# A change to a kernel

A Trainium2 kernel in Tile for eight cores. Each change is traced through the code before it is run; then its result is given, and at the end why.

## The inputs

From the reference program:

~~~python
D_MODEL = 1024
BATCH = 1
SEQ = 256
DEPTH = 2
GRID_W = 64
CTX_LEN = 256
NA_HEADS = 8
NA_HEAD_DIM = 64
NA_KH = 8
NA_KW = 16
NA_W = NA_HEADS * NA_HEAD_DIM
MLA_HEADS = 8
MLA_NOPE = 64
MLA_ROPE = 32
MLA_V = 64
MLA_Q_LORA = 256
MLA_KV_LORA = 128
MLA_OUT_W = MLA_HEADS * MLA_V
ROPE_THETA = 10000.0
Q_BLOCK = 128
MIX_W = NA_W + MLA_OUT_W
IN_COLS = 3 * NA_W + MLA_Q_LORA + MLA_KV_LORA + MLA_ROPE
SPLITS = [NA_W, 2 * NA_W, 3 * NA_W, 3 * NA_W + MLA_Q_LORA, 3 * NA_W + MLA_Q_LORA + MLA_KV_LORA]
POOL_WINDOWS = (2, 4, 8, 16)
POOL_GROUPS = len(POOL_WINDOWS)
POOL_GROUP = D_MODEL // POOL_GROUPS
FFN_DIM = 2816
N_EXPERTS = 8
TOP_K = 2
EXPERT_DIM = 3584
N_ATTN_LAYERS = (DEPTH + 1) // 2
N_POOL_LAYERS = DEPTH // 2
DEEPNORM_ALPHA = (2 * DEPTH) ** 0.25
DEEPNORM_BETA = (8 * DEPTH) ** -0.25
LN_EPS = 1e-5
RMS_EPS = 1e-6
kernel_name = 'hybrid_na_mla_pool_moe_trunk'
~~~

The reference program's inputs, by name, type and shape, before any split over the cores:

~~~text
x: bfloat16 [1, 256, 1024]
c: bfloat16 [1, 1024]
ctx: bfloat16 [1, 256, 1024]
c_ctx: bfloat16 [1024]
mod_w: bfloat16 [2, 1024, 6144]
mod_b: bfloat16 [2, 6144]
ln1_g: bfloat16 [2, 1024]
ln1_b: bfloat16 [2, 1024]
ln2_g: bfloat16 [2, 1024]
ln2_b: bfloat16 [2, 1024]
attn_w_in: bfloat16 [1, 1024, 1952]
na_rel_bias: bfloat16 [1, 8, 15, 31]
mla_q_norm: bfloat16 [1, 256]
mla_w_q_up: bfloat16 [1, 256, 768]
mla_kv_norm: bfloat16 [1, 128]
mla_w_kv_up: bfloat16 [1, 128, 1024]
attn_w_out: bfloat16 [1, 1024, 1024]
ffn_w_gate: bfloat16 [1, 1024, 2816]
ffn_w_up: bfloat16 [1, 1024, 2816]
ffn_w_down: bfloat16 [1, 2816, 1024]
pool_w: bfloat16 [1, 4, 256, 256]
pool_scale: bfloat16 [1, 1024]
moe_router: bfloat16 [1, 1024, 8]
moe_w_gate: bfloat16 [1, 8, 1024, 3584]
moe_w_up: bfloat16 [1, 8, 1024, 3584]
moe_w_down: bfloat16 [1, 8, 3584, 1024]
~~~

## The kernel

This version passes the check below. Parts that the changes do not touch are left out, as marked.

~~~python
import numpy as np
import ml_dtypes
import concourse.bass as bass
from concourse import mybir
F32 = mybir.dt.float32
BF = mybir.dt.bfloat16
I32 = mybir.dt.int32
U32 = mybir.dt.uint32
ACT = mybir.ActivationFunctionType
ALU = mybir.AluOpType
AX = mybir.AxisListType
ALL = ("core_a", "core_b", "hbm")
GROUPS = [list(range(8))]
ALPHA = 4 ** 0.25
BIG = -1.0e30
def input_shard_spec():
    return {
        "c": (None, ALL),
        "c_ctx": (ALL,),
        "mod_w": (None, ALL, None),
        "na_rel_bias": (None, ALL, None, None),
        "mla_w_q_up": (None, None, ALL),
# ... lines 23 to 30 left out
def _tables():
# ... lines 32 to 43 left out
    tq = np.ones((128, 256), np.float32)
# ... lines 45 to 52 left out
    fold = np.zeros((64, 128), np.float32)
# ... lines 54 to 70 left out
    return tq, tk, fold, mask, cnt
def _norm_t(nc, i, ptiles, sums, pst, sb, ident, pT):
    p = ptiles[i]
    ri = sb([128, 1])
# ... lines 75 to 77 left out
    for kt in range(4):
# ... lines 79 to 84 left out
def kernel(tc, ins, outs):
# ... lines 86 to 89 left out
    tq_d = nc.inline_tensor(tq_np, name="tq")
    tk_d = nc.inline_tensor(tk_np, name="tk")
    fold_d = nc.inline_tensor(fold_np, name="fold")
# ... lines 93 to 95 left out
    with (
# ... lines 97 to 100 left out
        tc.tile_pool(name="ps", bufs=8, space=bass.MemoryType.PSUM) as ps,
        tc.manual_schedule(engines={mybir.EngineType.SP, mybir.EngineType.Activation, mybir.EngineType.DVE, mybir.EngineType.PE}),
    ):
        pid = nc.partition_id()
        uid = [0]
        early = tc.sbuf_pool(name="early", bufs=1)
        wp = early.__enter__()
        cur = [wp]
        def sb(shape, dt=F32, pool=None, name=None):
            uid[0] += 1
            return (pool or cur[0]).tile(shape, dt, name=name or f"t{uid[0]}")
        def pst(shape, dt=F32):
            return ps.tile(shape, dt, name="g")
        mm = nc.tensor.matmul
        def gather(send, pat, recv, alltoall=False, mid=None):
            with tc.collective(replica_groups=GROUPS, shared_outs=[recv], sems=1) as cc:
                (r,) = cc.sems
                kw = {"rearrange": pat} if alltoall else {"repeat": pat}
                inc = cc.remote_dma_broadcast_einops(recv, send, remote_sem=r, **kw)
                if mid is not None:
                    mid()
                cc.wait_inc(r, inc, acquire=[recv])
        def warm(n):
            if n:
                wt = pst([128, 512])
                for _ in range(n):
                    mm(wt[:], lhsT=ones[:], rhs=zer[:], start=True, stop=True)
        ld = nc.sync.dma_start
        nc.scalar.preload_act_table_set("natural_log_exp_and_others")
        cT = sb([128, 2], BF)
        nc.scalar.dma_start(out=cT[:, 0:1], in_=ins["c"].rearrange("a p -> p a"))
        nc.scalar.dma_start(out=cT[:, 1:2], in_=ins["c_ctx"][:].rearrange("(p a) -> p a", a=1))
        m0 = wp.tile([128, 2048], BF, name="m0")
        ld(out=m0[:, 0:1024], in_=ins["mod_w"][0, :, 0:1024])
        ld(out=m0[:, 1024:2048], in_=ins["mod_w"][0, :, 1024:2048])
        xown = wp.tile([64, 1024], BF, name="xown")
        ld(out=xown[0:32, :], in_=ins["x"][0, bass.ds(pid * 32, 32), :])
        ld(out=xown[32:64, :], in_=ins["ctx"][0, bass.ds(pid * 32, 32), :])
        ident = cp.tile([128, 128], BF, name="ident_s")
        prow1 = sb([96, 128], BF)
        ld(out=prow1[:], in_=ins["mod_b"].rearrange("l (k p) -> (l k) p", p=128))
        w_in = ins["attn_w_in"][0].rearrange("(k p) c -> p k c", p=128)
        wlat = wp.tile([128, 8, 416], BF, name="wlat")
        for h in range(2):
            ld(out=wlat[:, 4 * h:4 * h + 4, :], in_=w_in[:, 4 * h:4 * h + 4, 1536:1952])
        steps = []
        wts = {}
        def then(out_, in_):
            width = 4 if out_.dtype == F32 else 2
            us = width * int(np.prod(out_.shape)) / 330e3 * (2 if width * out_.shape[-1] < 512 else 1)
            steps.append((us, out_, in_))
        def release(us, after=None):
            if after is not None:
                jk = sb([1, 1], after.dtype, pool=kp)
                ld(out=jk[:], in_=after)
            while steps and us > 0:
                c, o_, i_ = steps.pop(0)
                ld(out=o_, in_=i_)
                us -= c
        tkt = cp.tile([64, 64], F32, name="tkt")
        then(tkt[:], tk_d[bass.ds(pid, 1), :, :].rearrange("a p f -> p (a f)"))
        fold = cp.tile([64, 128], F32, name="fold_s")
        then(fold[:], fold_d[:])
        m1 = wp.tile([128, 4096], BF, name="m1")
        then(m1[:, 0:1024], ins["mod_w"][0, :, 2048:3072])
        wna = wp.tile([128, 8, 3, 64], BF, name="wna")
        for j in range(3):
            then(wna[:, :, j, :], w_in[:, :, bass.ds(pid * 64 + 512 * j, 64)])
        wq = wp.tile([128, 2, 128], BF, name="wq")
        then(wq[:, :, 0:96], ins["mla_w_q_up"][0].rearrange("(k p) c -> p k c", p=128))
        wkv = wp.tile([128, 128], BF, name="wkv")
        then(wkv[:], ins["mla_w_kv_up"][0])
        tq = cp.tile([128, 256], F32, name="tq_s")
        then(tq[:], tq_d[:])
        namask = cp.tile([128, 2, 256], BF, name="namask_s")
        then(namask[:], mask_d[:])
        nab = wp.tile([128, 2, 256], BF, name="nab")
        rb_ = ins["na_rel_bias"]
        for t in range(2):
            for a_ in range(2):
                src = bass.AP(rb_, (6 - 2 * t + a_) * 31 - 48, [[1, 64], [31, 4], [1, 64]])
                then(nab[64 * a_:64 * a_ + 64, t, :].rearrange("p (a b) -> p a b", a=4), src)
        flip = cp.tile([128, 128], BF, name="flip_s")
        m2 = wp.tile([128, 6144], BF, name="m2")
        for j in range(1, 4):
            then(m1[:, 1024 * j:1024 * j + 1024], ins["mod_w"][0, :, 2048 + 1024 * j:3072 + 1024 * j])
        for j in range(6):
            then(m2[:, 1024 * j:1024 * j + 1024], ins["mod_w"][1, :, 1024 * j:1024 + 1024 * j])
        prow3 = wp.tile([72, 128], BF, name="prow3")
        for i, nm in enumerate(("ln1_g", "ln1_b", "ln2_g", "ln2_b")):
            then(prow3[16 * i:16 * i + 16, :], ins[nm].rearrange("l (k p) -> (l k) p", p=128))
        then(prow3[64:72, :], ins["pool_scale"].rearrange("l (k p) -> (l k) p", p=128))
        wo = bp.tile([128, 1024], BF, name="wo", offset=21504)
        for j in range(2):
            then(wo[64 * j:64 * j + 64, :], ins["attn_w_out"][0, bass.ds(pid * 64 + 512 * j, 64), :])
        fg = bp.tile([128, 8, 352], BF, name="fg", offset=0)
        fu = bp.tile([128, 8, 352], BF, name="fu", offset=5632)
        for h in range(2):
            for w_, nm in ((fg, "ffn_w_gate"), (fu, "ffn_w_up")):
                then(w_[:, 4 * h:4 * h + 4, :], ins[nm][0].rearrange("(k p) c -> p k c", p=128)[:, 4 * h:4 * h + 4, :])
        cnt = cp.tile([128, 128], F32, name="cnt_s")
        then(cnt[:], cnt_d[bass.ds(pid, 1), :, :].rearrange("a p f -> p (a f)"))
        fd = bp.tile([128, 3, 1024], BF, name="fd", offset=11264)
        for t in range(2):
            then(fd[:, t, :], ins["ffn_w_down"][0, 128 * t:128 * t + 128, :])
        then(fd[0:96, 2, :], ins["ffn_w_down"][0, 256:352, :])
        pw = bp.tile([128, 4, 2, 256], BF, name="pw", offset=17408)
        then(pw[:], ins["pool_w"][0].rearrange("g (k p) c -> p g k c", p=128))
        rw = bp.tile([128, 8, 8], BF, name="rw", offset=23552)
        then(rw[:], ins["moe_router"][0].rearrange("(k p) e -> p k e", p=128))
        tri = cp.tile([128, 128], BF, name="tri_s")
        id8 = cp.tile([8, 8], F32, name="id8_s")
        then(id8[:], id8_d[:])
        io8 = cp.tile([128, 8], F32, name="io8_s")
        io256 = cp.tile([128, 256], BF, name="io256_s")
        io512 = cp.tile([128, 512], F32, name="io512_s")
        lnr = cp.tile([128, 2, 128], BF, name="lnr")
        for i, nm in enumerate(("ln2_g", "ln2_b")):
            then(lnr[:, i, :], ins[nm][1:2, bass.ds(pid * 128, 128)].to_broadcast([128, 128]))
        grow, brow = lnr[:, 0, :], lnr[:, 1, :]
        def load_expert(e):
            if e > 5:
                wgu, wd = wts[e - 6]
            elif e == 5:
                wgu = bp.tile([128, 2, 8, 448], BF, name="wgu5", offset=0)
                wd = bp.tile([128, 4, 1024], BF, name="wd5", offset=14336)
            else:
                pool_e = lp if e in (3, 4) else ep
                wgu = pool_e.tile([128, 2, 8, 448], BF, name="wgu")
                wd = pool_e.tile([128, 4, 1024], BF, name="wd")
            wts[e] = (wgu, wd)
            if e in (0, 1, 2, 5):
                (nc.gpsimd if e == 5 else nc.vector).memset(wd[0:64, 3, :], 0.0)
            for i, nm in enumerate(("moe_w_gate", "moe_w_up")):
                src = ins[nm][0, e].rearrange("(k p) c -> p k c", p=128)
                for hf in range(2):
                    then(wgu[:, i, 4 * hf:4 * hf + 4, :], src[:, 4 * hf:4 * hf + 4, :])
            dsrc = ins["moe_w_down"][0, e]
            for t in range(3):
                then(wd[:, t, :], dsrc[128 * t:128 * t + 128, :])
            then(wd[64:128, 3, :], dsrc[384:448, :])
        for e in range(3):
            load_expert(e)
        ones = cp.tile([128, 128], BF, name="ones")
        nc.vector.memset(ones[:], 1.0)
        onesm = cp.tile([128, 3, 128], BF, name="onesm")
        for i, n in enumerate((1024, 256, 128)):
            nc.vector.memset(onesm[:, i, :], 1.0 / n)
        onep = cp.tile([128, 128], BF, name="onep")
# ... lines 250 to 254 left out
        zer = cp.tile([128, 512], BF, name="zer")
        nc.gpsimd.memset(zer[:], 0.0)
        onesf = cp.tile([128, 8], F32, name="onesf")
        nc.vector.memset(onesf[:], 1.0)
        eps6 = cp.tile([128, 1], F32, name="eps6")
        nc.vector.memset(eps6[:], 1e-6)
        eps5 = cp.tile([128, 1], F32, name="eps5")
# ... lines 262 to 283 left out
        release(3.2, after=s4[0:1, 3:4])
# ... lines 285 to 287 left out
        xo = kp.tile([128, 8, 64], BF, name="xo")
# ... lines 289 to 295 left out
        par = sb([128, 72], pool=kp)
        gqk = sb([128, 3])
        def lnp(i, l):
            return par[:, 16 * i + 8 * l:16 * i + 8 * l + 8]
        wkr = wp.tile([128, 8, 64], BF, name="wkr")
# ... lines 301 to 313 left out
        def bc(v, n=32):
            return v.unsqueeze(2).to_broadcast([128, 8, n])
# ... lines 316 to 326 left out
        hT = wp.tile([128, 8, 512], BF, name="hT")
        release(1.2, after=hhi[0:1, 0, 63:64])
# ... lines 329 to 345 left out
        nc.scalar.activation(sq[:, 64:128], pkv, ACT.Square)
        def mod_rest(p_, lo, hi, base=8):
            for b in range(lo, hi):
                wsrc = m1[:, 128 * b:128 * b + 128] if b < 32 else m2[:, 128 * (b - 32):128 * (b - 32) + 128]
                mm(p_[:, b - base, :], lhsT=wsrc, rhs=s4[:], start=True, stop=True)
        def mod_sum(p_, n, dst):
            t_ = sb([128, n], pool=kp)
            nc.scalar.copy(t_[:], p_[:, :, 2])
            nc.vector.tensor_tensor(dst, p_[:, :, 0], t_[:], ALU.add)
        pt2 = pst([128, 4], BF)
        nc.tensor.transpose(pt2[:, 0:3], prow2[:], ident[0:3, 0:3])
        nc.vector.tensor_copy(gqk[:], pt2[:, 0:3])
        prc = pst([128, 8, 4])
        mod_rest(prc, 0, 8, 0)
        pss = pst([128, 96])
        for m in range(2):
# ... lines 362 to 366 left out
        trk = sb([64, 64])
        nc.vector.tensor_tensor(trk[:], pkr, tkt[:], ALU.mult)
        lat = sb([128, 192])
        pfold = pst([128, 64])
        mm(pfold[:], lhsT=fold[:], rhs=trk[:], start=True, stop=True)
        nc.scalar.copy(lat[:, 128:192], pfold[:])
        for m in range(2):
            nc.vector.scalar_tensor_tensor(lat[:, 32 * m:32 * m + 32], pq[m], gqk[:, m:m + 1], rs[:, 0:32], ALU.mult, ALU.mult)
        nc.vector.scalar_tensor_tensor(lat[:, 64:128], pkv, gqk[:, 2:3], rs[:, 32:96], ALU.mult, ALU.mult)
        e2 = sb([128, 384], BF)
        nc.vector.tensor_copy(e2[:, 0:192], lat[:])
        nc.vector.tensor_tensor(e2[:, 192:384], lat[:], e2[:, 0:192], ALU.subtract)
        lg = sb([128, 8, 384], BF)
        warm(6)
        e1c = sb([128, 8])
        mod_sum(prc, 8, e1c[:])
        e1cr = sb([128, 8, 8])
        mvg = sb([128, 8], pool=kp)
        with tc.collective(replica_groups=GROUPS, shared_outs=[hT[:], lg[:], e1cr[:]], sems=3) as cc:
            r0, r1, r2 = cc.sems
            i0 = cc.remote_dma_broadcast_einops(hT[:], hhi[:].rearrange("p k t -> p (k t)"), remote_sem=r0, repeat="R p f -> S p R f")
            i2 = cc.remote_dma_broadcast_einops(e1cr[:], e1c[:], remote_sem=r2, repeat="R p f -> S p R f")
            i1 = cc.remote_dma_broadcast_einops(lg[:], e2[:], remote_sem=r1, repeat="R p f -> S p R f")
            cc.wait_inc(r0, i0, acquire=[hT[:]])
            cc.wait_inc(r1, i1, acquire=[lg[:]])
            cc.wait_inc(r2, i2, acquire=[e1cr[:]])
        release(14.3, after=e2[0:1, 383:384])
        for g in range(2):
            for h in range(2):
                nc.scalar.copy(wq[:, :, 96 + 16 * g + 8 * h:104 + 16 * g + 8 * h],
                                      wq[:, :, 64 + 16 * g + 8 * (1 - h):72 + 16 * g + 8 * (1 - h)])
        pqa = pst([64, 256])
        for k in range(8):
            mm(pqa[:].rearrange("p (r t) -> p r t", r=8), lhsT=wna[:, k, 0, :], rhs=hk[:, k, :, 0:32], start=(k == 0), stop=(k == 7))
        pka = pst([128, 512])
        for s in range(2):
            for k in range(8):
                mm(pka[:, 256 * s:256 * s + 256].rearrange("p (r t) -> p r t", r=8), lhsT=wna[:, k, 1:3, :],
                   rhs=hk[:, k, :, 32 * (1 - s):32 * (1 - s) + 32], start=(k == 0), stop=(k == 7))
        qa = sb([64, 256], BF)
        nc.scalar.mul(qa[:], pqa[:], 0.125)
        ka = sb([64, 512], BF)
        nc.vector.tensor_copy(ka[:], pka[0:64, :])
        vT = sb([128, 512], BF)
        nc.scalar.copy(vT[64:128, :], pka[64:128, :])
        scs = [pst([128, 512]) for _ in range(2)]
        for t in range(2):
            mm(scs[t][:], lhsT=qa[:, 128 * t:128 * t + 128], rhs=ka[:], start=True, stop=False)
            mm(scs[t][:, 256:512], lhsT=flip[:], rhs=nab[:, t, :], start=False, stop=False)
            mm(scs[t][:, 256:512], lhsT=ident[:], rhs=namask[:, t, :], start=False, stop=True)
        pva = pst([128, 4, 64], BF)
        for t in range(4):
            nc.tensor.transpose(pva[:, t, :], vT[64:128, 128 * t:128 * t + 128], ident[64:128, 64:128])
        pT = sb([128, 2, 4, 256], BF)
        va = sb([128, 4, 64], BF)
        vb = sb([128, 4, 64], BF)
        pb = [sb([128, 512], BF) for _ in range(4)]
        nmx = [sb([128, 1]) for _ in range(4)]
        ssum = [sb([128, 1]) for _ in range(4)]
        oT = sb([128, 256], BF, pool=kp)
        def s_max(i):
            nc.vector.tensor_reduce(nmx[i][:], scs[i][:], AX.X, ALU.max, negate=True)
        def s_exp(i):
            nc.scalar.activation(pb[i][:], scs[i][:], ACT.Exp, bias=nmx[i][:], accum_out=ssum[i][:])
        def s_norm(i):
            nc.vector.reciprocal(ssum[i][:], ssum[i][:])
            nc.vector.tensor_scalar(out=pb[i][:], in0=pb[i][:], scalar1=ssum[i][:], scalar2=None, op0=ALU.mult)
        def s_trans(i, eng):
            ptp = pst([128, 4, 128], BF)
            for kt in range(4):
                nc.tensor.transpose(ptp[:, kt, :], pb[i][:, 128 * kt:128 * kt + 128], ident[:])
            dst = pT[:, i // 2, :, 128 * (i % 2):128 * (i % 2) + 128]
            if eng == "act":
                nc.scalar.copy(dst, ptp[:])
            else:
                nc.vector.tensor_copy(dst, ptp[:])
        def s_pv(h):
            v = (va, vb)[h]
            sl = slice(64 * h, 64 * h + 64)
            for kt in range(4):
                mm(po[sl, :], lhsT=v[:, kt, :], rhs=pT[:, h, kt, :], start=(kt == 0), stop=(kt == 3))
        s_max(0)
        s_exp(0)
        s_max(1)
        s_exp(1)
        nc.scalar.copy(va[:], pva[:])
        s_norm(0)
        pqm = pst([128, 256])
        n = 0
        for k in range(2):
            for o in (0, 192):
                mm(pqm[:].rearrange("p (r t) -> p r t", r=8), lhsT=wq[:, k, :], rhs=lg[:, :, o + 32 * k:o + 32 * k + 32],
                   start=(n == 0), stop=(n == 3))
                n += 1
        pkn = pst([64, 512])
        for i, o in enumerate((64, 256)):
            mm(pkn[:].rearrange("p (r t) -> p r t", r=8), lhsT=wkv[:, 0:64], rhs=lg[:, :, o:o + 64], start=(i == 0), stop=(i == 1))
        khi = sb([128, 512], BF)
        klo = sb([128, 512], BF)
        nc.gpsimd.tensor_copy(khi[64:128, :].rearrange("p (r t) -> p r t", r=8), lg[64:128, :, 128:192])
        nc.gpsimd.tensor_copy(klo[64:128, :].rearrange("p (r t) -> p r t", r=8), lg[64:128, :, 320:384])
        nc.scalar.copy(khi[0:64, :], pkn[:])
        qf = sb([128, 256])
        nc.vector.tensor_tensor(qf[:], pqm[:], tq[:], ALU.mult)
        qhi = sb([128, 256], BF)
        nc.vector.tensor_copy(qhi[:], qf[:])
        qlo = sb([128, 256], BF)
        nc.vector.tensor_tensor(qlo[:], qf[:], qhi[:], ALU.subtract)
        nc.vector.tensor_tensor(klo[0:64, :], pkn[:], khi[0:64, :], ALU.subtract)
        scs += [pst([128, 512]) for _ in range(2)]
        for t in range(2):
            sl = slice(128 * t, 128 * t + 128)
            mm(scs[2 + t][:], lhsT=qhi[:, sl], rhs=khi[:], start=True, stop=False)
            mm(scs[2 + t][:], lhsT=qlo[:, sl], rhs=khi[:], start=False, stop=False)
            mm(scs[2 + t][:], lhsT=qhi[:, sl], rhs=klo[:], start=False, stop=True)
        pvb = pst([128, 4, 64])
        for t in range(8):
            b = 64 * (t % 2)
            mm(pvb[b:b + 64, t // 2, :], lhsT=lg[:, t, 64:128], rhs=wkv[:, 64:128], start=True, stop=True)
        po = pst([128, 256])
        s_max(2)
        s_exp(2)
        s_norm(1)
        s_trans(0, "dve")
        s_max(3)
        s_trans(1, "act")
        s_exp(3)
        nc.scalar.copy(vb[:], pvb[:])
        s_norm(2)
        s_pv(0)
        s_trans(2, "dve")
        prm = pst([128, 72, 4])
        mod_rest(prm, 8, 40)
        s_norm(3)
        nc.vector.tensor_reduce(mvg[:], e1cr[:].rearrange("p r f -> p f r"), AX.X, ALU.add)
        nc.vector.tensor_tensor(mvg[:], mvg[:], mb[:, 16:24], ALU.add)
        s_trans(3, "act")
        pt3 = pst([128, 72], BF)
        nc.tensor.transpose(pt3[:], prow3[:], ident[0:72, 0:72])
        nc.vector.tensor_copy(par[:], pt3[:])
        nc.vector.tensor_copy(oT[0:64, :], po[0:64, :])
        s_pv(1)
        nc.vector.tensor_copy(oT[64:128, :], po[64:128, :])
        mv = sb([128, 72], pool=kp)
        e1b = sb([128, 72], pool=kp)
        e1br = sb([128, 8, 72], pool=kp)
        def modv(l, ch):
            if (l, ch) == (0, 2):
                return mvg[:]
            o = ch * 8 - 24 if l == 0 else 24 + ch * 8
            return mv[:, o:o + 8]
        def ytiles():
            return [pst([128, 2, 256]) for _ in range(4)]
        def rs_send(yps, us, gv, extra=False):
            ya = [cur[0].tile([128, 8, 4, 32], BF, name=f"ysend{h}") for h in range(2)]
            yr_ = [cur[0].tile([128, 8, 128], BF, name=f"yrecv{h}") for h in range(2)]
            for b in range(4):
                src = yps[b][:].rearrange("p f (d t) -> p d f t", d=8)
                dst = ya[b // 2][:, :, 2 * (b % 2):2 * (b % 2) + 2, :]
                if b % 2:
                    for f in range(2):
                        nc.scalar.activation(dst[:, :, f, :], src[:, :, f, :], ACT.Copy, scale=gv[:, 2 * b + f:2 * b + f + 1])
                else:
                    nc.vector.tensor_tensor(dst, src, gv[:, 2 * b:2 * b + 2].unsqueeze(1).unsqueeze(3).to_broadcast([128, 8, 2, 32]), ALU.mult)
            if extra:
                mod_sum(prm, 72, e1b[:])
            with tc.collective(replica_groups=GROUPS, shared_outs=[yr_[0][:], yr_[1][:]] + ([e1br[:]] if extra else []), sems=3 if extra else 2) as cc:
                inc = []
                for h in range(2):
                    inc.append(cc.remote_dma_broadcast_einops(yr_[h][:], ya[h][:].rearrange("p d f t -> p d (f t)"), remote_sem=cc.sems[h],
                                                          rearrange="R P S F -> S P R F"))
                if extra:
                    ib = cc.remote_dma_broadcast_einops(e1br[:], e1b[:], remote_sem=cc.sems[2], repeat="R p f -> S p R f")
                for h in range(2):
                    cc.wait_inc(cc.sems[h], inc[h], acquire=[yr_[h][:]])
                if extra:
                    cc.wait_inc(cc.sems[2], ib, acquire=[e1br[:]])
            release(us, after=ya[1][0:1, 0, 0, 0:1])
            return yr_
        def rs_sum(yr_, xa):
            ps_ = [pst([128, 4, 32]) for _ in range(2)]
            for h in range(2):
                for i in range(2):
                    mm(ps_[h][:], lhsT=ident[:], rhs=xa[:, 4 * h:4 * h + 4, i, :], start=(i == 0), stop=False)
            warm(4)
            for h in range(2):
                for r in range(8):
                    mm(ps_[h][:].rearrange("p f t -> p (f t)"), lhsT=ident[:], rhs=yr_[h][:, r, :], start=False, stop=(r == 7))
            return ps_
        def fuse(gain, beta, sc, sh):
            gb = sb([128, 2, 8], pool=kp)
            nc.gpsimd.tensor_tensor(gb[:, 0, :], gain, sc, ALU.mult)
            nc.gpsimd.tensor_tensor(gb[:, 1, :], beta, sc, ALU.mult)
            nc.gpsimd.tensor_tensor(gb[:, 1, :], gb[:, 1, :], sh, ALU.add)
            return gb
        def layernorm(rp, gain, beta, gb, dst, keep):
            r2 = sb([128, 8, 2, 32], BF, name="ln_r2")
            for h in range(2):
                sl = slice(4 * h, 4 * h + 4)
                nc.scalar.activation(r2[:, sl, 1, :], rp[h], ACT.Square)
            for h in range(2):
                sl = slice(4 * h, 4 * h + 4)
                nc.vector.tensor_copy(r2[:, sl, 0, :], rp[h])
            pstat = pst([128, 2, 32])
            for k in range(8):
                mm(pstat[:], lhsT=onesm[:, 0, :], rhs=r2[:, k, :, :], start=(k == 0), stop=(k == 7))
            st = sb([128, 32], name="ln_st")
            nc.scalar.activation(st[:], pstat[:, 0, :], ACT.Square)
            var = sb([128, 32], pool=kp, name="ln_var")
            nc.vector.scalar_tensor_tensor(var[:], pstat[:, 1, :], 1e-5, st[:], ALU.add, ALU.subtract)
            mean = sb([128, 32], name="ln_mean")
            nc.vector.tensor_copy(mean[:], pstat[:, 0, :])
            nc.scalar.activation(var[:], var[:], ACT.Ln)
            nc.scalar.activation(var[:], var[:], ACT.Exp, scale=-0.5)
            rstd = var[:].unsqueeze(1).to_broadcast([128, 8, 32])
            r = sb([128, 8, 32], pool=kp, name="ln_r")
            rg = sb([128, 8, 32], name="ln_rg")
            for h in range(2):
                sl = slice(4 * h, 4 * h + 4)
                nc.vector.tensor_tensor(r[:, sl, :], rp[h], mean[:].unsqueeze(1).to_broadcast([128, 4, 32]), ALU.subtract)
            nc.vector.tensor_tensor(rg[:], r[:], bc(gb[:, 0, :]), ALU.mult)
            nc.vector.tensor_tensor(rg[:], rg[:], rstd, ALU.mult)
            nc.vector.tensor_tensor(dst, rg[:], bc(gb[:, 1, :]), ALU.add)
            xn = sb([128, 8, 32], pool=kp)
            xb = sb([128, 8, 2, 32], BF, pool=kp) if keep else None
            def rest():
                tc.keep_in_program_order(nc.gpsimd.tensor_tensor(xn[:], r[:], rstd, ALU.mult))
                nc.gpsimd.tensor_tensor(xn[:], xn[:], bc(gain), ALU.mult)
                nc.gpsimd.tensor_tensor(xn[:], xn[:], bc(beta), ALU.add)
                nc.gpsimd.tensor_scalar(out=xn[:], in0=xn[:], scalar1=ALPHA, scalar2=None, op0=ALU.mult)
                if keep:
                    nc.gpsimd.tensor_copy(xb[:, :, 0, :], xn[:])
                    nc.gpsimd.tensor_tensor(xb[:, :, 1, :], xn[:], xb[:, :, 0, :], ALU.subtract)
            return xn, xb, rest
        yps = ytiles()
        for f in range(8):
            mm(yps[f // 2][:, f % 2, :], lhsT=wo[:, 128 * f:128 * f + 128], rhs=oT[:], start=True, stop=True)
        mod_rest(prm, 40, 80)
        early.__exit__(None, None, None)
        late = tc.sbuf_pool(name="late", bufs=2, reuse_waits="tile")
        lp = late.__enter__()
        mid = tc.sbuf_pool(name="mid", bufs=1, reuse_waits="tile")
        cur[0] = mid.__enter__()
        for e in (3, 4):
            load_expert(e)
        yr0 = rs_send(yps, 4.8, modv(0, 2), True)
        nc.vector.tensor_reduce(mv[:], e1br[:].rearrange("p r f -> p f r"), AX.X, ALU.add)
        nc.vector.tensor_tensor(mv[:], mv[:], mb[:, 24:96], ALU.add)
        gb0 = fuse(lnp(0, 0), lnp(1, 0), modv(0, 4), modv(0, 3))
        gb1 = fuse(lnp(2, 0), lnp(3, 0), modv(1, 1), modv(1, 0))
        gb2 = fuse(lnp(0, 1), lnp(1, 1), modv(1, 4), modv(1, 3))
        gps = sb([128, 8], pool=kp)
        nc.gpsimd.tensor_tensor(gps[:], modv(1, 2), par[:, 64:72], ALU.mult)
        g2o = kp.tile([128, 1], F32, name="g2o")
        nc.gpsimd.tensor_copy(g2o[:], modv(1, 5)[:, bass.ds(pid, 1)])
        g2d = kp.tile([128, 2, 128], BF, name="g2d")
        g2f = sb([128, 128])
        nc.gpsimd.tensor_scalar(out=g2f[:], in0=ident[:], scalar1=g2o[:], scalar2=None, op0=ALU.mult)
        nc.gpsimd.tensor_copy(g2d[:, 0, :], g2f[:])
        nc.gpsimd.tensor_tensor(g2d[:, 1, :], g2f[:], g2d[:, 0, :], ALU.subtract)
        g2row = kp.tile([128, 128], F32, name="g2row")
# ... lines 628 to 632 left out
        warm(8)
        release(11.3, after=h1[0:1, 0, 0:1])
        hv = h1g[:].rearrange("p r (f t) -> p f r t", f=8)
        for e in (3, 4):
            nc.vector.memset(wts[e][1][0:64, 3, :], 0.0)
        hid = sb([128, 3, 256], BF)
        for c in range(3):
            rows = 128 if c < 2 else 96
            pgu = pst([128, 2, 256])
            for i, w in enumerate((fg, fu)):
                for k in range(8):
                    mm(pgu[0:rows, i, :].rearrange("p (r t) -> p r t", r=8), lhsT=w[:, k, 128 * c:128 * c + rows], rhs=hv[:, k, :, :],
# ... lines 645 to 648 left out
        nc.scalar.preload_act_table_set("natural_log_exp_and_others")
        yps = ytiles()
        for f in range(8):
            for c in range(3):
                rows = 128 if c < 2 else 96
                mm(yps[f // 2][:, f % 2, :], lhsT=fd[0:rows, c, 128 * f:128 * f + 128], rhs=hid[0:rows, c, :], start=(c == 0), stop=(c == 2))
        yr1 = rs_send(yps, 5.6, modv(0, 5))
        pg2 = pst([128, 128])
# ... lines 657 to 660 left out
        xa2, _, rest2 = layernorm([t_[:] for t_ in rs_sum(yr1, xb1)], lnp(2, 0), lnp(3, 0), gb1, hx[:, :, 8:40], False)
# ... lines 662 to 675 left out
        release(10.0, after=e6[0:1, 0, 0:1])
# ... lines 677 to 679 left out
        def ends(t_, fl, o, edge):
            return t_[:, fl:8, o:o + 2 * edge].rearrange("p f (s t) -> p f s t", s=2)[:, :, :, 0:8]
# ... lines 682 to 689 left out
        py = [pst([128, 4, 32]) for _ in range(2)]
# ... lines 691 to 713 left out
        def to_tok(j):
            for k in range(8):
                nc.tensor.transpose(pht[j][:, 128 * k:128 * k + 128], h2h[:, k, j::2], ident[:])
# ... lines 717 to 734 left out
        h2t = mp.tile([128, 2, 1024], BF, name="h2t", bufs=1)
        lgl = mp.tile([128, 2, 8], F32, name="lgl", bufs=1)
        ax2r = mp.tile([128, 8, 2, 32], BF, name="ax2r", bufs=1)
# ... lines 738 to 747 left out
        release(1.2, after=lg2[0:1, 0, 0:1])
        release(100, after=h2s[0:1, 1, 0:1])
# ... lines 750 to 768 left out
        def gate_weights():
            nc.vector.tensor_scalar(out=w12[:, :, 0:1], in0=w12[:, :, 1:2], scalar1=1.0, scalar2=None, op0=ALU.add)
            nc.vector.reciprocal(w12[:, :, 0:1], w12[:, :, 0:1])
            nc.vector.tensor_tensor(w12[:, :, 1:2], w12[:, :, 1:2], w12[:, :, 0:1], ALU.mult)
            for i in range(2):
                nc.vector.tensor_tensor(eq[:, i, :, :], eq[:, i, :, :], w12[:, :, i:i + 1].to_broadcast([128, 2, 8]), ALU.mult)
            nc.vector.tensor_tensor(gal[:], eq[:, 0, :, :], eq[:, 1, :, :], ALU.add)
        pgu = [pst([128, 2, 256]) for _ in range(4)]
        yps = [pst([128, 2, 256]) for _ in range(3)]
        for t_ in pgu + yps:
            mm(t_[:].rearrange("p a b -> p (a b)"), lhsT=ones[:], rhs=zer[:], start=True, stop=True)
        prk = pst([128, 24])
# ... lines 781 to 789 left out
        ysl = mp.tile([128, 8, 768], BF, name="ysl", bufs=1)
        hse = [mp.tile([128, 8, 256], BF, name=f"hse{b}", bufs=1) for b in range(2)]
        hid2 = [mp.tile([128, 4, 256], BF, name=f"hid2{b}", bufs=1) for b in range(2)]
        sil = [mp.tile([128, 256], BF, name=f"sil{b}", bufs=1) for b in range(2)]
# ... lines 794 to 796 left out
        sel = [mp.tile([128, 2, 256], BF, name=f"sel{b}", bufs=1) for b in range(2)]
        def select(e):
            eng = nc.vector
            for j in range(2):
                eng.tensor_scalar(out=sel[e % 2][:, j, :], in0=io256[:], scalar1=rks[:, 8 * j + e:8 * j + e + 1], scalar2=None, op0=ALU.is_equal)
        select(0)
        nb = sb([128, 8])
        nc.vector.tensor_copy(nb[:], prk[:, 16:24])
        off = sb([128, 9])
        nc.vector.memset(off[:, 0:1], 0.0)
        nc.vector.tensor_tensor_scan(off[:, 1:9], onesf[:, 0:8], nb[:], 0.0, ALU.mult, ALU.add)
        offi = sb([1, 8], I32)
        nc.vector.tensor_copy(offi[:], off[0:1, 0:8])
        pos = sb([128, 2, 8])
        nc.vector.tensor_tensor(pos[:], prk[:, 0:16].rearrange("p (j e) -> p j e", j=2),
                                off[:, 0:8].unsqueeze(1).to_broadcast([128, 2, 8]), ALU.add)
        nc.gpsimd.tensor_tensor(pos[:], pos[:], msk[:].rearrange("p (j e) -> p j e", j=2), ALU.mult)
        yps.append(pst([128, 2, 256]))
        ET = mybir.EngineType
        why = "counts of 256 tokens"
        def rload(ap, eng, lo, hi):
            return nc.values_load(ap, engines=[eng], min_val=lo, max_val=hi, skip_runtime_bounds_check_because=why)
        sil_sh = {}
        def counts(e):
            n_pe = rload(cnti[0:1, e:e + 1], ET.PE, 48, 256)
            n_act = rload(cnti[0:1, e:e + 1], ET.Activation, 48, 256)
            spe = nc.tensor.shape_register(e)
            nc.tensor.move_shape([spe], [[(1, n_pe)]])
            sac = nc.scalar.shape_register(e)
            ssl = nc.scalar.shape_register(8 + e)
            nc.scalar.move_shape([sac, ssl], [[(1, n_act), (256, 2)], [(1, n_act)]])
            sil_sh[e] = ssl
            return spe, sac
        def gather_e(e, spe, sac, bs):
            st = sel[e % 2]
            for b in bs:
                for f in range(2):
                    for j in range(2):
                        mm(pgu[b][:, f, :].shape_from_register(spe), lhsT=h2t[:, j, 256 * b + 128 * f:256 * b + 128 * f + 128],
                           rhs=st[:, j, :].shape_from_register(spe), start=(j == 0), stop=(j == 1))
                nc.scalar.activation(hse[e % 2][:, 2 * b:2 * b + 2, :].shape_from_register(sac), pgu[b][:].shape_from_register(sac), ACT.Copy)
        def gate_up(e, spe):
            ys = y_out(e - 1) if e else [lambda: None] * 3
            ys[0]()
            for c in range(4):
                lo, c0 = (0, 128 * c) if c < 3 else (64, 320)
                for i in range(2):
                    for k in range(8):
                        mm(pgu[c][:, i, :].shape_from_register(spe), lhsT=wts[e][0][:, i, k, c0:c0 + 128],
                           rhs=hse[e % 2][:, k, :].shape_from_register(spe), start=(k == 0), stop=(k == 7))
                s = sil[c % 2]
                nc.scalar.activation(s[lo:128, :].shape_from_register(sil_sh[e]), pgu[c][lo:128, 0, :].shape_from_register(sil_sh[e]), ACT.Silu)
                nc.vector.tensor_tensor(hid2[e % 2][lo:128, c, :], s[lo:128, :], pgu[c][lo:128, 1, :], ALU.mult)
                if c < 2:
                    ys[c + 1]()
            if e in (1, 2):
                load_expert(e + 5)
                release(100)
            if e == 7:
                send_half(0)
        def down(e, spe, part):
            for f in range(8):
                for c in ((0, 1), (2, 3))[part]:
                    mm(yps[f // 2][:, f % 2, :].shape_from_register(spe), lhsT=wts[e][1][:, c, 128 * f:128 * f + 128],
                       rhs=hid2[e % 2][:, c, :].shape_from_register(spe), start=(c == 0 and f % 2 == 0), stop=(c == 3), skip_group_check=True)
        def y_out(e):
            if e == 0:
                o_d = o_a = 0
            else:
                o_d = rload(offi[0:1, e:e + 1], ET.DVE, 0, 512)
                o_a = rload(offi[0:1, e:e + 1], ET.Activation, 0, 512)
            def v(b, f, n):
                nc.vector.tensor_copy(ysl[:, f:f + n, bass.ds(o_d, 256)], yps[b][:, f % 2:f % 2 + n, :])
            def a(b, f, n):
                nc.scalar.copy(ysl[:, f:f + n, bass.ds(o_a, 256)], yps[b][:, f % 2:f % 2 + n, :])
            return [lambda: (v(0, 0, 2), a(2, 4, 2)), lambda: (v(1, 2, 1), a(3, 6, 2)), lambda: a(1, 3, 1)]
        gsl = mp.tile([128, 2, 512], BF, name="gsl", bufs=1)
        pr2 = sb([128, 2, 4])
        gs2 = mp.tile([128, 2, 512], BF, name="gs2", bufs=1)
        def combine_pos():
            nc.vector.tensor_reduce(pr2[:, :, 0:1], pos[:], AX.X, ALU.max)
            nc.vector.tensor_reduce(pr2[:, :, 1:2], pos[:], AX.X, ALU.add)
            nc.vector.tensor_tensor(pr2[:, :, 1:2], pr2[:, :, 1:2], pr2[:, :, 0:1], ALU.subtract)
            gq = sb([128, 2, 8])
            nc.vector.tensor_tensor(gq[:], pos[:], pr2[:, :, 0:1].to_broadcast([128, 2, 8]), ALU.is_equal)
            nc.vector.tensor_tensor(gq[:], gq[:], gal[:], ALU.mult)
            nc.vector.tensor_reduce(pr2[:, :, 2:3], gq[:], AX.X, ALU.add)
            nc.vector.tensor_reduce(pr2[:, :, 3:4], gal[:], AX.X, ALU.add)
            nc.vector.tensor_tensor(pr2[:, :, 3:4], pr2[:, :, 3:4], pr2[:, :, 2:3], ALU.subtract)
        def combine_half(j):
                nc.gpsimd.tensor_scalar(out=gsl[:, j, :], in0=io512[:], scalar1=pr2[:, j, 0:1], scalar2=pr2[:, j, 2:3], op0=ALU.is_equal, op1=ALU.mult)
                nc.gpsimd.tensor_scalar(out=gs2[:, j, :], in0=io512[:], scalar1=pr2[:, j, 1:2], scalar2=pr2[:, j, 3:4], op0=ALU.is_equal, op1=ALU.mult)
                nc.gpsimd.tensor_tensor(gsl[:, j, :], gsl[:, j, :], gs2[:, j, :], ALU.add)
        ysm = [None, None]
        def sum_half(h):
            ysm[h] = [pst([128, 128]) for _ in range(2)]
            for q in range(2):
                for r in range(8):
                    mm(ysm[h][q][:], lhsT=hse[h][:, r, 128 * q:128 * q + 128], rhs=ident[:], start=(r == 0), stop=(r == 7))
                nc.vector.tensor_tensor(yT[:, 2 * h + q, :], ysm[h][q][:], g2row[:], ALU.mult)
        def send_half(h):
            gather(ysl[:, :, 256 * h:256 * h + 256], "R p S x -> S p R x", hse[h][:], alltoall=True)
        ax2t = mp.tile([128, 2, 2, 128], BF, name="ax2t", bufs=1)
        def combine_t():
            for i in range(2):
                for j in range(2):
                    nc.gpsimd.tensor_copy(ax2t[:, i, j, :].rearrange("p (r q) -> p r q", r=8),
                                          ax2r[:, :, i, :].rearrange("p r (q j) -> p r j q", j=2)[:, :, j, :])
        sp = {0: counts(0)}
        gather_e(0, *sp[0], range(4))
        mm(yps[3][:].rearrange("p a b -> p (a b)"), lhsT=ones[:], rhs=zer[:], start=True, stop=True)
        hooks = {1: gate_weights, 2: combine_pos, 3: lambda: combine_half(0), 4: lambda: combine_half(1), 5: combine_t}
        for e in range(8):
            if e + 1 < 8:
                select(e + 1)
            if e in hooks:
                hooks[e]()
            gate_up(e, sp[e][0])
            if e == 7:
                o_last = [rload(offi[0:1, 7:8], ET.DVE, 0, 512), rload(offi[0:1, 7:8], ET.Activation, 0, 512)]
                nc.scalar.preload_act_table_set("natural_log_exp_and_others")
            if e + 1 < 8:
                sp[e + 1] = counts(e + 1)
            down(e, sp[e][0], 0)
            if e + 1 < 8:
                gather_e(e + 1, *sp[e + 1], range(4))
            down(e, sp[e][0], 1)
        for b in range(2):
            nc.vector.tensor_copy(ysl[:, 2 * b:2 * b + 2, bass.ds(o_last[0], 256)], yps[b][:])
            nc.scalar.copy(ysl[:, 4 + 2 * b:6 + 2 * b, bass.ds(o_last[1], 256)], yps[2 + b][:])
        send_half(1)
        pG = pst([128, 4, 256], BF)
        for q in range(4):
            for j in range(2):
                nc.tensor.transpose(pG[:, q, 128 * j:128 * j + 128], gsl[:, j, 128 * q:128 * q + 128], ident[:])
        gm = mp.tile([128, 4, 256], BF, name="gm", bufs=1)
        nc.vector.tensor_copy(gm[:], pG[:])
        yT = mp.tile([128, 4, 128], BF, name="yT", bufs=1)
        prt = [pst([128, 128]) for _ in range(2)]
        for j in range(2):
            for i in range(2):
                mm(prt[j][:], lhsT=ax2t[:, i, j, :], rhs=ident[:], start=(i == 0), stop=False)
        sum_half(0)
        for j in range(2):
# ... lines 941 to 950 left out
        def st_v(j):
            nc.vector.tensor_scalar(out=rt[:, j, :], in0=prt[j][:], scalar1=1.0, scalar2=0.0, op0=ALU.mult, op1=ALU.add, accum_out=sst[:, j:j + 1])
        def st_a(j):
            nc.scalar.activation(sjk[:, j, :], prt[j][:], ACT.Square, accum_out=sst[:, 2 + j:3 + j])
# ... lines 955 to 960 left out
        tot = sb([128, 4])
        nc.vector.tensor_reduce(tot[:], ssr[:].rearrange("p r f -> p f r"), AX.X, ALU.add)
        msq = sb([128, 2])
        nc.vector.scalar_tensor_tensor(msq[:], tot[:, 0:2], 1.0 / 1024.0, tot[:, 0:2], ALU.mult, ALU.mult)
# ... lines 965 to 974 left out
        xr = [mp.tile([128, 8, 128], BF, name=f"hse{j}", bufs=1) for j in range(2)]
# ... lines 976 to 984 left out
~~~

## The check

Each version is built for the chip and then run in the instruction-level simulator with its race detector on. The run must end, and the outputs must be finite and agree with the reference within bounds. A version can fail by a data race, a semaphore race, a deadlock, NaN or inf, wrong values, a read of memory that it has not written, or a refusal by the build. The simulator fills memory that was never written with NaN and refuses most reads of bytes that still belong to an earlier tile. Tile gives a tile its slot at its first write; tiles of one tag take their slots in the order in which the code first writes them, while other ready work may be reordered; a deadlock over slots is found when the kernel is built.

## Change 1, to the kernel above

~~~diff
--- before.py
+++ after.py
@@ -143,6 +143,10 @@
         wlat = wp.tile([128, 8, 416], BF, name="wlat")
         for h in range(2):
             ld(out=wlat[:, 4 * h:4 * h + 4, :], in_=w_in[:, 4 * h:4 * h + 4, 1536:1952])
+        tkt = cp.tile([64, 64], F32, name="tkt")
+        ld(out=tkt[:], in_=tk_d[bass.ds(pid, 1), :, :].rearrange("a p f -> p (a f)"))
+        fold = cp.tile([64, 128], F32, name="fold_s")
+        ld(out=fold[:], in_=fold_d[:])
         steps = []
         wts = {}
         def then(out_, in_):
@@ -157,10 +161,6 @@
                 c, o_, i_ = steps.pop(0)
                 ld(out=o_, in_=i_)
                 us -= c
-        tkt = cp.tile([64, 64], F32, name="tkt")
-        then(tkt[:], tk_d[bass.ds(pid, 1), :, :].rearrange("a p f -> p (a f)"))
-        fold = cp.tile([64, 128], F32, name="fold_s")
-        then(fold[:], fold_d[:])
         m1 = wp.tile([128, 4096], BF, name="m1")
         then(m1[:, 0:1024], ins["mod_w"][0, :, 2048:3072])
         wna = wp.tile([128, 8, 3, 64], BF, name="wna")
@@ -187,9 +187,6 @@
         for j in range(6):
             then(m2[:, 1024 * j:1024 * j + 1024], ins["mod_w"][1, :, 1024 * j:1024 + 1024 * j])
         prow3 = wp.tile([72, 128], BF, name="prow3")
-        for i, nm in enumerate(("ln1_g", "ln1_b", "ln2_g", "ln2_b")):
-            then(prow3[16 * i:16 * i + 16, :], ins[nm].rearrange("l (k p) -> (l k) p", p=128))
-        then(prow3[64:72, :], ins["pool_scale"].rearrange("l (k p) -> (l k) p", p=128))
         wo = bp.tile([128, 1024], BF, name="wo", offset=21504)
         for j in range(2):
             then(wo[64 * j:64 * j + 64, :], ins["attn_w_out"][0, bass.ds(pid * 64 + 512 * j, 64), :])
@@ -198,6 +195,9 @@
         for h in range(2):
             for w_, nm in ((fg, "ffn_w_gate"), (fu, "ffn_w_up")):
                 then(w_[:, 4 * h:4 * h + 4, :], ins[nm][0].rearrange("(k p) c -> p k c", p=128)[:, 4 * h:4 * h + 4, :])
+                i = 2 * h + (nm == "ffn_w_up")
+                then(prow3[16 * i:16 * i + 16, :], ins[("ln1_g", "ln1_b", "ln2_g", "ln2_b")[i]].rearrange("l (k p) -> (l k) p", p=128))
+        then(prow3[64:72, :], ins["pool_scale"].rearrange("l (k p) -> (l k) p", p=128))
         cnt = cp.tile([128, 128], F32, name="cnt_s")
         then(cnt[:], cnt_d[bass.ds(pid, 1), :, :].rearrange("a p f -> p (a f)"))
         fd = bp.tile([128, 3, 1024], BF, name="fd", offset=11264)
@@ -390,7 +390,7 @@
             cc.wait_inc(r0, i0, acquire=[hT[:]])
             cc.wait_inc(r1, i1, acquire=[lg[:]])
             cc.wait_inc(r2, i2, acquire=[e1cr[:]])
-        release(14.3, after=e2[0:1, 383:384])
+        release(12.0, after=e2[0:1, 383:384])
         for g in range(2):
             for h in range(2):
                 nc.scalar.copy(wq[:, :, 96 + 16 * g + 8 * h:104 + 16 * g + 8 * h],
@@ -408,15 +408,31 @@
         ka = sb([64, 512], BF)
         nc.vector.tensor_copy(ka[:], pka[0:64, :])
         vT = sb([128, 512], BF)
-        nc.scalar.copy(vT[64:128, :], pka[64:128, :])
+        pqm = pst([128, 256])
+        n = 0
+        for k in range(2):
+            for o in (0, 192):
+                mm(pqm[:].rearrange("p (r t) -> p r t", r=8), lhsT=wq[:, k, :], rhs=lg[:, :, o + 32 * k:o + 32 * k + 32],
+                   start=(n == 0), stop=(n == 3))
+                n += 1
+        pkn = pst([64, 512])
+        for i, o in enumerate((64, 256)):
+            mm(pkn[:].rearrange("p (r t) -> p r t", r=8), lhsT=wkv[:, 0:64], rhs=lg[:, :, o:o + 64], start=(i == 0), stop=(i == 1))
         scs = [pst([128, 512]) for _ in range(2)]
         for t in range(2):
             mm(scs[t][:], lhsT=qa[:, 128 * t:128 * t + 128], rhs=ka[:], start=True, stop=False)
             mm(scs[t][:, 256:512], lhsT=flip[:], rhs=nab[:, t, :], start=False, stop=False)
             mm(scs[t][:, 256:512], lhsT=ident[:], rhs=namask[:, t, :], start=False, stop=True)
-        pva = pst([128, 4, 64], BF)
-        for t in range(4):
-            nc.tensor.transpose(pva[:, t, :], vT[64:128, 128 * t:128 * t + 128], ident[64:128, 64:128])
+        qf = sb([128, 256])
+        nc.vector.tensor_tensor(qf[:], pqm[:], tq[:], ALU.mult)
+        qhi = sb([128, 256], BF)
+        nc.vector.tensor_copy(qhi[:], qf[:])
+        khi = sb([128, 512], BF)
+        klo = sb([128, 512], BF)
+        nc.gpsimd.tensor_copy(khi[64:128, :].rearrange("p (r t) -> p r t", r=8), lg[64:128, :, 128:192])
+        nc.gpsimd.tensor_copy(klo[64:128, :].rearrange("p (r t) -> p r t", r=8), lg[64:128, :, 320:384])
+        nc.scalar.copy(khi[0:64, :], pkn[:])
+        nc.scalar.copy(vT[64:128, :], pka[64:128, :])
         pT = sb([128, 2, 4, 256], BF)
         va = sb([128, 4, 64], BF)
         vb = sb([128, 4, 64], BF)
@@ -444,35 +460,17 @@
             v = (va, vb)[h]
             sl = slice(64 * h, 64 * h + 64)
             for kt in range(4):
-                mm(po[sl, :], lhsT=v[:, kt, :], rhs=pT[:, h, kt, :], start=(kt == 0), stop=(kt == 3))
+                mm(po[h][sl, :], lhsT=v[:, kt, :], rhs=pT[:, h, kt, :], start=(kt == 0), stop=(kt == 3))
         s_max(0)
         s_exp(0)
-        s_max(1)
-        s_exp(1)
-        nc.scalar.copy(va[:], pva[:])
-        s_norm(0)
-        pqm = pst([128, 256])
-        n = 0
-        for k in range(2):
-            for o in (0, 192):
-                mm(pqm[:].rearrange("p (r t) -> p r t", r=8), lhsT=wq[:, k, :], rhs=lg[:, :, o + 32 * k:o + 32 * k + 32],
-                   start=(n == 0), stop=(n == 3))
-                n += 1
-        pkn = pst([64, 512])
-        for i, o in enumerate((64, 256)):
-            mm(pkn[:].rearrange("p (r t) -> p r t", r=8), lhsT=wkv[:, 0:64], rhs=lg[:, :, o:o + 64], start=(i == 0), stop=(i == 1))
-        khi = sb([128, 512], BF)
-        klo = sb([128, 512], BF)
-        nc.gpsimd.tensor_copy(khi[64:128, :].rearrange("p (r t) -> p r t", r=8), lg[64:128, :, 128:192])
-        nc.gpsimd.tensor_copy(klo[64:128, :].rearrange("p (r t) -> p r t", r=8), lg[64:128, :, 320:384])
-        nc.scalar.copy(khi[0:64, :], pkn[:])
-        qf = sb([128, 256])
-        nc.vector.tensor_tensor(qf[:], pqm[:], tq[:], ALU.mult)
-        qhi = sb([128, 256], BF)
-        nc.vector.tensor_copy(qhi[:], qf[:])
         qlo = sb([128, 256], BF)
         nc.vector.tensor_tensor(qlo[:], qf[:], qhi[:], ALU.subtract)
         nc.vector.tensor_tensor(klo[0:64, :], pkn[:], khi[0:64, :], ALU.subtract)
+        s_max(1)
+        s_exp(1)
+        pva = pst([128, 4, 64], BF)
+        for t in range(4):
+            nc.tensor.transpose(pva[:, t, :], vT[64:128, 128 * t:128 * t + 128], ident[64:128, 64:128])
         scs += [pst([128, 512]) for _ in range(2)]
         for t in range(2):
             sl = slice(128 * t, 128 * t + 128)
@@ -483,30 +481,27 @@
         for t in range(8):
             b = 64 * (t % 2)
             mm(pvb[b:b + 64, t // 2, :], lhsT=lg[:, t, 64:128], rhs=wkv[:, 64:128], start=True, stop=True)
-        po = pst([128, 256])
+        po = [pst([128, 256]) for _ in range(2)]
+        s_norm(0)
+        nc.scalar.copy(va[:], pva[:])
         s_max(2)
         s_exp(2)
         s_norm(1)
         s_trans(0, "dve")
         s_max(3)
+        s_exp(3)
         s_trans(1, "act")
-        s_exp(3)
-        nc.scalar.copy(vb[:], pvb[:])
         s_norm(2)
         s_pv(0)
         s_trans(2, "dve")
-        prm = pst([128, 72, 4])
-        mod_rest(prm, 8, 40)
+        nc.scalar.copy(vb[:], pvb[:])
         s_norm(3)
+        s_trans(3, "act")
         nc.vector.tensor_reduce(mvg[:], e1cr[:].rearrange("p r f -> p f r"), AX.X, ALU.add)
         nc.vector.tensor_tensor(mvg[:], mvg[:], mb[:, 16:24], ALU.add)
-        s_trans(3, "act")
-        pt3 = pst([128, 72], BF)
-        nc.tensor.transpose(pt3[:], prow3[:], ident[0:72, 0:72])
-        nc.vector.tensor_copy(par[:], pt3[:])
-        nc.vector.tensor_copy(oT[0:64, :], po[0:64, :])
+        nc.vector.tensor_copy(oT[0:64, :], po[0][0:64, :])
         s_pv(1)
-        nc.vector.tensor_copy(oT[64:128, :], po[64:128, :])
+        nc.vector.tensor_copy(oT[64:128, :], po[1][64:128, :])
         mv = sb([128, 72], pool=kp)
         e1b = sb([128, 72], pool=kp)
         e1br = sb([128, 8, 72], pool=kp)
@@ -601,7 +596,11 @@
         yps = ytiles()
         for f in range(8):
             mm(yps[f // 2][:, f % 2, :], lhsT=wo[:, 128 * f:128 * f + 128], rhs=oT[:], start=True, stop=True)
-        mod_rest(prm, 40, 80)
+        prm = pst([128, 72, 4])
+        mod_rest(prm, 8, 80)
+        pt3 = pst([128, 72], BF)
+        nc.tensor.transpose(pt3[:], prow3[:], ident[0:72, 0:72])
+        nc.scalar.copy(par[:], pt3[:])
         early.__exit__(None, None, None)
         late = tc.sbuf_pool(name="late", bufs=2, reuse_waits="tile")
         lp = late.__enter__()
@@ -807,6 +806,7 @@
         nc.vector.tensor_tensor_scan(off[:, 1:9], onesf[:, 0:8], nb[:], 0.0, ALU.mult, ALU.add)
         offi = sb([1, 8], I32)
         nc.vector.tensor_copy(offi[:], off[0:1, 0:8])
+        nc.vector.tensor_scalar(out=offi[:, 7:8], in0=off[0:1, 7:8], scalar1=-256.0, scalar2=None, op0=ALU.add)
         pos = sb([128, 2, 8])
         nc.vector.tensor_tensor(pos[:], prk[:, 0:16].rearrange("p (j e) -> p j e", j=2),
                                 off[:, 0:8].unsqueeze(1).to_broadcast([128, 2, 8]), ALU.add)
@@ -913,7 +913,7 @@
                 hooks[e]()
             gate_up(e, sp[e][0])
             if e == 7:
-                o_last = [rload(offi[0:1, 7:8], ET.DVE, 0, 512), rload(offi[0:1, 7:8], ET.Activation, 0, 512)]
+                o_last = [rload(offi[0:1, 7:8], ET.DVE, 0, 256), rload(offi[0:1, 7:8], ET.Activation, 0, 256)]
                 nc.scalar.preload_act_table_set("natural_log_exp_and_others")
             if e + 1 < 8:
                 sp[e + 1] = counts(e + 1)
@@ -922,8 +922,8 @@
                 gather_e(e + 1, *sp[e + 1], range(4))
             down(e, sp[e][0], 1)
         for b in range(2):
-            nc.vector.tensor_copy(ysl[:, 2 * b:2 * b + 2, bass.ds(o_last[0], 256)], yps[b][:])
-            nc.scalar.copy(ysl[:, 4 + 2 * b:6 + 2 * b, bass.ds(o_last[1], 256)], yps[2 + b][:])
+            nc.vector.tensor_copy(ysl[:, 2 * b:2 * b + 2, 256:768][:, :, bass.ds(o_last[0], 256)], yps[b][:])
+            nc.scalar.copy(ysl[:, 4 + 2 * b:6 + 2 * b, 256:768][:, :, bass.ds(o_last[1], 256)], yps[2 + b][:])
         send_half(1)
         pG = pst([128, 4, 256], BF)
         for q in range(4):
~~~

### Trace

1. Hunks in order.
- `tkt` and `fold` (`cp`) leave the `then` list and are loaded at once by `ld`.
- The `prow3` loads (tile in `wp`, pool "early") move behind `wo` and are interleaved with the `fg`/`fu` quarters; `pool_scale` follows last.
- `release(14.3, ...)` becomes `release(12.0, ...)`.
- `pqm`, `pkn`, `qf`, `qhi`, `khi`, `klo` move ahead of the first softmax; `vT` copy and `pva` move later (PSUM tag "g", 8 slots).
- `po` becomes two PSUM tiles; `s_exp(3)`, the `vb` copy and `s_trans(3)` move.
- `prm` and `pt3` move behind the `wo` matmuls; `par` is copied by ScalarE.
- `offi[0:1, 7:8]` has 256 taken off; `o_last` bounds become 0..256; the last `ysl` writes go through the view `256:768`.

2. `tkt` and `fold`. Both tiles are named before the `ld` that writes them, and their readers (`trk`, `pfold`) come far later. An early load reads only `tk_d` and `fold_d`, which are inline tensors. Closed. However, these two entries also leave the list whose costs `release` counts, so every release point shifts.

3. What is a `then` entry worth? `us = width * prod / 330e3`, doubled if the last row is under 512 bytes. The new list has these costs:
- `m1[:, 0:1024]`: 262144 bytes, 0.794.
- `wna`: three entries of 131072 bytes with 128-byte rows, 0.794 each.
- `wq`: 49152 bytes, doubled, 0.298.
- `wkv`: 32768 bytes, doubled, 0.199.
- `tq` and `namask`: 131072 bytes each, 0.397 each (512-byte rows of `namask` are not under 512).
- `nab`: four entries of 32768 bytes, doubled, 0.199 each.
- `m1` rest: 3 × 0.794; `m2`: 6 × 0.794.
- `wo`: two of 0.397.
- `fg`/`fu` quarters: 128·4·352·2 = 360448 bytes, 704-byte rows, 1.092 each.
- `prow3` sixteens: 4096 bytes, doubled, 0.025 each; `pool_scale`: 0.012.

4. Does everything that `pt3` reads get issued before `pt3`? The loop is `while steps and us > 0`, so it pops until the budget is used up.
- `release(3.2)`: `m1` piece and three `wna` make 3.178; 0.022 is left, so `wq` is popped too (3.475). Stop.
- `release(1.2)`: `wkv`, `tq`, `namask`, one `nab` make 1.192; 0.008 is left, so a second `nab` goes (1.390). Stop.
- `release(12.0)`: two `nab` 0.397; three `m1` 2.780; six `m2` 7.547; `wo` 8.341; `fg` h=0 9.433; `prow3` i=0 9.458; `fu` h=0 10.550; i=1 10.575; `fg` h=1 11.667; i=2 11.692. Budget 0.308 is left, so `fu` h=1 is popped, 12.785. Stop.

Still in `steps`: `prow3[48:64]` (`ln2_b`), `prow3[64:72]` (`pool_scale`), then `cnt` and the rest.

5. Is there another release before the transpose? Between `release(12.0, ...)` and `pt3` the printed lines are continuous, and none calls `release`; `rs_send` is defined there but is first called at `yr0 = rs_send(yps, 4.8, modv(0, 2), True)`, behind `early.__exit__`. Lines 285 to 345 are partly left out; the count rests on the printed calls, 3.2 and 1.2. For comparison, the old list gave 3.376, then 1.291, then 14.3 carried past all of `prow3`, `cnt` and two `fd` entries, so the old order had every row issued. The new one is short by two entries.

6. What does `nc.tensor.transpose(pt3[:], prow3[:], ident[0:72, 0:72])` then see? Its input is all 72 rows. Rows 0..47 have their writer earlier in the program, rows 48..71 have none. Tile draws a dependency only on accesses traced before, so no wait can reach the later DMA. `prow3` is a fresh named tile in a one-buffer pool and no other line writes it. Its last 24 partitions are unwritten, hence NaN in this simulator. A transpose is a matmul against identity per the Trainium skill's TensorE page. `par` columns 48..71 feed `lnp(3, ...)` and `gps`, so the data is really used. The two late DMAs then go to `prow3` within `rs_send`, after the "early" pool has closed; that is a second fault, later in order.

7. Other places, PSUM slots. First writes run `pqa`, `pka`, `pqm`, `pkn`, `scs0`, `scs1`, `pva`, `scs2` (in some rotation of 8), then `scs3` after `qa`, `pvb` after the `ka` and `vT` copies. `ptp0` follows `qf`, `ptp1` follows `khi`/`klo`, `po[0]` follows `s_exp(0)`, `ptp2` follows `s_exp(1)`, `ptp3` follows the `va` copy, `po[1]` follows `s_exp(2)`. The four `yps` need `s_exp(3)`, the `vb` copy and the copies of `ptp0` and `ptp1`; `prm` and `pt3` come behind the `wo` matmuls, which need both `oT` copies. Every releaser precedes its successor in the code, so no cycle shows.

8. In-order queues. ScalarE runs `khi`, `vT`, `s_exp(0)`, `s_exp(1)`, `va`, `s_exp(2)`, `s_exp(3)`, `s_trans(1)`. `s_exp(3)` waits on `s_max(3)`, which VectorE reaches after the `s_trans(0)` copy; that needs only `s_norm(0)` and PE. PE does not wait on anything behind `s_exp(3)` before the `scs` matmuls. Closed. Splitting `po` also puts the `oT` read and `s_pv(1)` in separate banks, and `po[h][sl, :]` reads back the same 64 rows that are written.

9. `offi`. Eight counts of at most 256 summing to 512 put `off[7]` in 256..512, so the stored value is within 0..256. `ysl[..., 256:768]` plus 0..256 plus 256 ends at most at 768 of 768. The second write of `offi[:, 7:8]` is on VectorE behind the copy, over the same tile, and Tile orders the pair. `y_out` is called for e up to 6 only, so the shifted entry has no other reader. Values agree.

10. Weighing. The attention reorder and the offset view close. The `release(12.0)` budget stops at `fu` h=1, so 24 rows of `prow3` are read by `pt3` with no earlier write, on every schedule. This is met before the write into the closed pool reaches the DMA queue. NaN in `par` would follow from the same cause, and a build refusal of the late write is possible but rests on no printed rule. The forecast is a read of memory never written.

Verdict before the run: it reads memory that it has not written, or goes out of bounds (chance of passing: 6 in 100).

### Result

The version deadlocked.

~~~text
concourse.bass_interp.DeadlockException: Deadlock detected!
Core 0, ins I-697, BassTilePoolBoundary (release boundary of pool early) from kernel.py::604 deadlocked waiting for instruction I-731, InstDMACopy from kernel.py::162 to complete in instruction I-697
Core 0, ins I-697, BassTilePoolBoundary (release boundary of pool early) from kernel.py::604 deadlocked waiting for instruction I-732, InstDMACopy from kernel.py::162 to complete in instruction I-697
Core 0, ins I-697, BassTilePoolBoundary (release boundary of pool early) from kernel.py::604 deadlocked waiting for instruction I-2720, BassTileRelease from test.py::544 to start in instruction I-697
Core 0, ins I-698, BassTilePoolBoundary (alloc boundary of pool late) from kernel.py::606 deadlocked waiting for instruction I-697, BassTilePoolBoundary (release boundary of pool early) from kernel.py::604 to start in instruction I-698
Core 0, ins I-701, BassTilePoolBoundary (alloc boundary of pool mid) from kernel.py::608 deadlocked waiting for instruction I-697, BassTilePoolBoundary (release boundary of pool early) from kernel.py::604 to start in instruction I-701
Core 0, ins I-712, InstTensorTensor from kernel.py::525 deadlocked waiting for instruction I-701, BassTilePoolBoundary (alloc boundary of pool mid) from kernel.py::608 to complete in instruction I-712
Core 0, ins I-713, InstActivation from kernel.py::523 deadlocked waiting for instruction I-701, BassTilePoolBoundary (alloc boundary of pool mid) from kernel.py::608 to complete in instruction I-713
Core 0, ins I-714, InstActivation from kernel.py::523 deadlocked waiting for instruction I-701, BassTilePoolBoundary (alloc boundary of pool mid) from kernel.py::608 to complete in instruction I-714
Core 0, ins I-714, Inst
~~~

## Trying a fix

Step 4 found the two stranded `prow3` loads, and step 6 their issue after "early" closes. The message, cut at its end, shows I-697 (release boundary of "early") awaiting I-731 and I-732, likely those loads. The budget must exceed 12.810.

~~~diff
--- before.py
+++ after.py
@@ -391,5 +391,5 @@
             cc.wait_inc(r1, i1, acquire=[lg[:]])
             cc.wait_inc(r2, i2, acquire=[e1cr[:]])
-        release(12.0, after=e2[0:1, 383:384])
+        release(12.9, after=e2[0:1, 383:384])
         for g in range(2):
             for h in range(2):
~~~

After `fu` h=1 the sum is 12.785, so 12.9 also issues `ln2_b` (12.810), `pool_scale` (12.822) and `cnt` (13.020). All 72 rows of `prow3` then have writers before `pt3`, and no early tile is written after its pool closes. `cnt` goes to `cp` and shares its slot with no other tile. Later releases shift slightly, within the final `release(100)`. The reordered PSUM tiles remain untested and are the main risk. Chance of passing: 86 in 100.

The patched version passed the check.

The run confirms that `release(12.9, ...)` removes the deadlock. It cures the fault at its source, with no part of the change taken back except 0.9 of the shortened budget; `cnt` is issued earlier too. "The budget must exceed 12.810" holds only for this list order, since moving the two loads ahead would also do, and the unrounded sum is 12.809. The counts in the try also assume that the left-out lines around the printed releases call no other `release`; the two loads that the message names from line 162 fit that. No run tested each hunk alone, and the patched version was not run on a chip.

## Why change 1 failed

What closes the cycle is the queue on which the two leftover loads stand. They are next issued by `release(us, after=ya[1][0:1, 0, 0, 0:1])` in `rs_send`, whose first `ld` reads `ya`. SP stands in `manual_schedule`, so the two follow that read. `ya` comes from `cur[0]`, by then pool mid, whose alloc boundary waits for the early boundary, and the `ya` writers wait for mid's. The early boundary waits for the two loads. The message shows the waits of the boundaries and of `ya` writers; it is cut before I-731 and I-732, so the link from the loads back to `ya` is read from the code.

The deciding rule, as the message shows it: a pool's release boundary waits for the accesses of its tiles, those traced after the exit included.

Before the change, `release(14.3, ...)` ran past all `prow3` entries, so no load into a tile of early was left over.

On a chip. The build stops while the instructions are being ordered, so no program exists and nothing reaches a chip.

The trace in hindsight. Steps 3 to 5 recount correctly. Step 6 reached the place: "go to `prow3` within `rs_send`, after the "early" pool has closed", but called this "a second fault, later in order" and went no further. Step 10 ranked the unwritten read first and left the late write as a possible "build refusal". What went unchecked was what the exit waits for and what stands ahead of the late DMAs on SP. The check's text puts deadlocks over slots at build time, before any simulated read can return NaN. Step 7 looked for cycles only among PSUM slots, and step 8 followed the ScalarE, VectorE and PE queues but not SP's.

The finding that `pt3` reads rows 48 to 71 unwritten holds by the code, but no run reached that read; the patched version lacks it, since `release(12.9, ...)` issues both entries ahead of the transpose.

To carry over. When a change shortens a budgeted load list or reorders it, list the loads still queued at each pool exit. A leftover access to a tile of the closing pool is a build deadlock, met before any unwritten read, when its queue keeps program order and it stands behind an instruction that depends on a pool whose alloc boundary waits for the closing one.
